# A change to a kernel

A Trainium2 kernel in raw Bass. Each change is traced through the code before it is run; then its result is given, and at the end why.

## The inputs

From the reference program:

~~~python
D_MODEL = 2048
BATCH = 1
SEQ = 256
DEPTH = 1
DEC_BATCH = 8
DEC_SEQ = 8
PAST_LEN = 1024
PAGE_SIZE = 128
ATT_HEADS = 8
HEAD_DIM = 128
ATT_W = ATT_HEADS * HEAD_DIM
SSM_W = D_MODEL - ATT_W
SSM_GROUP = 16
SSM_GROUPS = SSM_W // SSM_GROUP
SSM_STATE = 64
D_FF = 5632
CONV_W = 3
Q_BLOCK = 128
N_MOD = 6
IN_COLS = 3 * ATT_W + SSM_W + 2 * D_MODEL
DN_ALPHA = (2.0 * DEPTH) ** 0.25
DN_BETA = (8.0 * DEPTH) ** -0.25
LN_EPS = 1e-5
SB_BIAS_LO = -7.0
SB_BIAS_HI = -5.0
kernel_name = 'stick_breaking_s5_hybrid_step'
~~~

The reference program's inputs, by name, type and shape:

~~~text
x_prompt: float32 [1, 256, 2048]
x_sample: float32 [8, 8, 2048]
cache_k: float32 [1, 80, 128, 8, 128]
cache_v: float32 [1, 80, 128, 8, 128]
state_ssm_re: float32 [1, 8, 64, 64]
state_ssm_im: float32 [1, 8, 64, 64]
state_conv: float32 [1, 8, 2, 11264]
page_table: int32 [8, 8]
c_prompt: float32 [1, 2048]
c_sample: float32 [8, 2048]
w_ada: float32 [1, 2048, 12288]
b_ada: float32 [1, 12288]
w_in: float32 [1, 2048, 8192]
w_att_br: float32 [1, 1024, 2048]
w_ssm_br: float32 [1, 1024, 2048]
w_out: float32 [1, 2048, 2048]
sb_bias: float32 [1, 8]
ssm_a_re: float32 [1, 64, 64]
ssm_a_im: float32 [1, 64, 64]
ssm_log_dt: float32 [1, 64]
ssm_b_re: float32 [1, 64, 64, 16]
ssm_b_im: float32 [1, 64, 64, 16]
ssm_c_re: float32 [1, 64, 16, 64]
ssm_c_im: float32 [1, 64, 16, 64]
ssm_d: float32 [1, 1024]
w_glu: float32 [1, 1024, 1024]
b_glu: float32 [1, 1024]
ln1_g: float32 [1, 2048]
ln1_b: float32 [1, 2048]
w_up: float32 [1, 2048, 11264]
conv_w: float32 [1, 3, 11264]
conv_b: float32 [1, 11264]
w_down: float32 [1, 5632, 2048]
ln2_g: float32 [1, 2048]
ln2_b: float32 [1, 2048]
~~~

## The kernel

This version passes the check below. Parts that the changes do not touch are left out, as marked.

~~~python
import math
import concourse.bass as bass
from concourse import mybir
P = 128
F32 = mybir.dt.float32
F32R = mybir.dt.float32r
I32 = mybir.dt.int32
ALU = mybir.AluOpType
ACT = mybir.ActivationFunctionType
ds = bass.ds
D = 2048
NP = 256
SB, ST = 8, 8
T = NP + SB * ST
HEADS, HD = 8, 128
AW = HEADS * HD
SW = D - AW
GROUPS, GC, GS = 64, 16, 64
FF = 5632
PAGE, PAGES = 128, 8
KD = D // P
KA = AW // P
JF = FF // P
MODS = 6
NC = 1 + SB
CHUNK = 8
CP = NP // CHUNK
CT = CP + SB
GB = P // GC
# ... lines 30 to 37 left out
ROUND = 1.5 * 2.0 ** 23
PI_IN = 3.1415925
LOG_2 = (0.693359375, math.log(2.0) - 0.693359375)
# ... lines 41 to 46 stand in the diff
    def __init__(self, eng, sem):
        self.eng, self.sem, self.count, self.index = eng, sem, 0, None
    def begin(self, index, per_pass, first=0):
        self.index, self.per_pass, self.k, self.first = index, per_pass, 0, first
    def end(self, passes):
        assert self.k == self.per_pass, (self.k, self.per_pass)
        self.count, self.index = self.count + passes * self.per_pass, None
    def mark(self, instruction):
        instruction.then_inc(self.sem, 1)
# ... lines 56 to 59 left out
    def settle(self):
        at = self.count if self.index is None else self.index * self.per_pass + (self.count - self.first * self.per_pass + self.k)
        self.eng.wait_ge(self.sem, at)
    def step(self, instruction):
        self.mark(instruction)
        self.settle()
def hybrid_step(nc, x_prompt, x_sample, cache_k, cache_v, state_ssm_re, state_ssm_im, state_conv, page_table,
# ... lines 67 to 72 left out
    S = {}
    def sem(name):
        S[name] = nc.alloc_semaphore(name)
        return S[name]
    base = (nc.sbuf_base + 127) // 128 * 128
    def at(name, shape, offset, dtype=F32):
        return nc.alloc_sbuf_tensor_at(name, shape, dtype, offset=base + offset)
    CH = T * 4
    small, r_x, r_h = 0, 16384, 16384 + KD * CH
    r_ring = r_h + 2 * KD * CH
    r_split = r_ring + RING * KD * P * 4
    r_u = r_split + 4 * KD * P * 4
# ... lines 85 to 88 left out
    mod = at("mod", [P, MODS * KD, NC], small)
    par = at("par", [P, 256], small + 3456)
# ... lines 91 to 95 left out
    r_small2 = small + 7616
# ... lines 97 to 103 left out
    hH, hL = (at(n, [P, KD, T], r_h + i * KD * CH, F32R) for i, n in enumerate(("hH", "hL")))
# ... lines 105 to 130 left out
    a_raw = at("a_raw", [GROUPS, 2, P], r_tail + 2 * CH)
    log_dt = at("log_dt", [P, GROUPS], r_tail + 2 * CH + 1024)
    two_n = at("two_n", [P, GROUPS], r_tail + 2 * CH + 1280, I32)
# ... lines 134 to 140 stand in the diff
    stage = at("stage", [P, 3, AW], r_x)
    kstage = at("kstage", [P, 3, AW], r_h + 5 * AW * 4)
    vpage = [at(f"vpage{i}", [P, AW], r_ring + i * 4096) for i in range(PAGES)]
    kpage = [at(f"kpage{i}", [P, AW], o) for i, o in enumerate((*range(r_h, r_h + 5 * AW * 4, AW * 4), r_split, r_split + 4096, r_vtok + 2 * AW * 4))]
    kTp = [at(f"kTp{i}", [P, HEADS, PAGE], r_split + 8192 + i * 4096) for i in range(2)]
    HQ = HEADS * ST
# ... lines 147 to 158 left out
    U = at("U", [P, GROUPS, CT], r_ring)
    G = at("G", [P, 2, GROUPS, CT + 1], r_ring + 10240)
# ... lines 161 to 184 left out
    gl_part = at("gl_part", [P, T], r_h + 2 * CH)
    gate = [at(f"gate{i}", [P, T], r_tail + i * CH) for i in range(4)]
    part = [at(f"part{i}", [P, T], r_q + i * CH) for i in range(2)]
    mH, mL = (at(n, [P, KD, T], r_h + i * KD * CH, F32R) for i, n in enumerate(("mH", "mL")))
    centred_sq = at("centred_sq", [P, KD, T], r_u)
    mu, var, sd, rstd, newton = (at(n, [P, T], r_u + (KD + i) * CH) for i, n in enumerate(("mu", "var", "sd", "rstd", "newton")))
# ... lines 191 to 196 stand in the diff
    ext = [at(f"ext{i}", [P, EXT], r_f + i * EB) for i in range(4)]
    cvV, cvG = (at(n, [P, EXT], r_f + (4 + i) * EB) for i, n in enumerate(("cvV", "cvG")))
    prod = at("prod", [P, T], r_f + 6 * EB)
    rows_out = at("rows_out", [P, NC * 2, 2 * JF], r_f + 6 * EB + CH)
    rows_t = at("rows_t", [2 * JF, NC * 2, P], r_h)
    ytok = at("ytok", [P, 3, D], r_ring)
    bank = [nc.alloc_psum_tensor(f"bank{i}", [P, 512], F32) for i in range(8)]
    u_tok = nc.dram_tensor("u_tok", (T, SW), F32).ap()
    y_tok = nc.dram_tensor("y_tok", (T, SW), F32).ap()
    w1_d = nc.dram_tensor("w1_d", (BATCHES, P, GB * P), F32).ap()
# ... lines 207 to 212 stand in the diff
                 "w1_stored taps_stored p_stored zeros_stored h_ready hi_done split_done chunk_done  own_act "
                 "own_dve own_pool ytk_turned u_stored v_stored k_stored "
                 "head_staged pz_done  bias_landed carried p_exp_in p_ln p_s p_cs p_arg p_w p_pv att_p q_staged k_staged z_copied z_turned pv_rows o_act vnew_landed "
                 "k_flipped kt_dve kt_act scored s_e_in s_ln s_s s_r s_cs s_arg s_w s_pv att_s "
                 "ug_ready ug_dve ug_flipped swap_ready half_ready u_ready g_done g_read h0_landed scanned "
                 "x_spilled y_done y_read state_stored ytk_landed y_pre y_gelu y_ready "
                 "s_ready m_ready x_pre mean_done centred squared var_done var_ready "
                 "sd_ready rstd_ready scaled modulated h2_hi normed h2_ready conv_landed halo conv_ev gelu_done f_ready ext_read "
                 "rows_stored y_out angle_ready c_ready bias_spread").split():
        sem(name)
    ring_landed = [sem(f"ring_landed{i}") for i in range(RING)]
    gate_stored, gate_landed = ([sem(f"{n}{i}") for i in range(4)] for n in ("gate_stored", "gate_landed"))
    pring_landed = [sem(f"pring_landed{i}") for i in range(2)]
    uraw_landed, w1_landed, kt_landed, pt_landed, y_stored = ([sem(f"{n}{i}") for i in range(2)] for n in (
# ... lines 227 to 232 stand in the diff
    MERGE, OUT = GLU + KA, GLU + KA + 2 * KD
    FFN = OUT + KD
    stages = [("glu", GLU, KA // 4, [KA] * 4), ("merge", MERGE, KD // 2, [KA] * 4),
              ("out", OUT, KD // 4, [KD] * 4)]
# ... lines 237 to 248 stand in the diff
        return [block_of(x) for x in units_of[n] if x % UNITS == UNITS - 1]
    SLOT0 = PROJ + KA
    IN0, SWAP, SCAN0, FIN, OUT0 = 4, 9, 12, 19, 20
    SWAPS = [(n, min(n + 12, GROUPS)) for n in range(0, GROUPS, 12)]
    n0, j0 = FFN, 0
    for q, nj in enumerate(QUARTERS):
        stages.append((f"up{q}", n0, nj // 2, [KD] * 4))
        stages.append((f"down{q}", n0 + 2 * nj, KD // 4, [nj] * 4))
        n0, j0 = n0 + 2 * nj + KD, j0 + nj
    ks_of = {s[0]: s[3] for s in stages}
    first_of = {s[0]: s[1] for s in stages}
# ... lines 260 to 262 left out
    w_ada_d = w_ada[0].rearrange("(u k p) c -> u p k c", p=P, u=UNITS)
# ... lines 264 to 266 left out
    w_out_d = w_out[0].rearrange("(k p) c -> p k c", p=P)
    w_up_d = w_up[0].rearrange("(k p) c -> p k c", p=P)
    w_down_d = w_down[0].rearrange("(k p) c -> p k c", p=P)
    def wide(t):
        return t[:].rearrange("p k c -> p (k c)").rearrange("p (k c) -> p k c", c=BLOCK)
    def alone(eng):
        eng.sem_inc(S["carried"], 1)
    def passes(eng, stage, own, per_pass, body):
        n = passes_of[stage]
        with eng.Fori(0, n - 1) as i:
            if own:
                own.begin(i, per_pass)
            body(i, ks_of[stage])
            if own:
                own.end(n - 1)
        body(n - 1, ks_of[next_of[stage]] if stage in next_of else None)
# ... lines 283 to 306 left out
        for first, dst in ((0, stage), (3 * KA, vtok), (2 * KA, kstage)):
# ... lines 308 to 318 left out
        for first in (0, 4, 8):
            part_ = sources[first:first + 4]
            yield [(s, P) for s in part_], GROUPS, fin[:, first:first + len(part_), :]
    def conv_state_turns():
        for first in range(0, SB * 2, 4):
            yield ([(conv_raw[:, first + r, :], 2 * JF) for r in range(4)], P, conv_st[:, first:first + 4, :])
    def rows_out_turns():
        for first in range(0, NC * 2, 4):
# ... lines 327 to 338 left out
    with block:
        @block.sync
        def _(sp):
            sp.dma_start(crows[0:1, :], c_prompt).then_inc(S["c_landed"], 16)
            sp.dma_start(crows[1:NC, :], c_sample).then_inc(S["c_landed"], 16)
            def load(n, s, K, src):
                sp.wait_ge(S["split_done"], n + 1)
                alone(sp)
                sp.dma_start(ring[s][:, 0:K, :], src).then_inc(ring_landed[s], 16)
# ... lines 348 to 367 left out
            def column(n):
# ... lines 369 to 435 left out
            sp.wait_ge(S["chunk_done"], 2 + GLU)
# ... lines 437 to 457 left out
            sp.wait_ge(S["state_stored"], 64)
# ... lines 459 to 463 left out
            def glu_weights(m):
                sp.dma_start(gring[m % RING][:], w_glu_d[:, :, m * P:(m + 1) * P]).then_inc(ring_landed[m % RING], 16)
# ... lines 466 to 470 left out
            for m in range(RING, KA):
                sp.wait_ge(S["split_done"], GLU + m + 1)
                glu_weights(m)
            sp.wait_ge(S["pv_rows"], SB + 1)
            def merge_loads(i):
                for cc in range(4):
                    load(i * 4 + (MERGE + cc), cc, KA, (w_ssm_d if cc % 2 else w_att_d)[:, :, ds((i * 2 + cc // 2) * P, P)])
                    sp.wait_ge(acc_free[cc % 2], i * 2 + (nth_pair(MERGE) + cc // 2))
                    alone(sp)
                    sp.dma_start(gate[cc][:], gates_d[ds(i * 2 + (cc // 2 + cc % 2 * KD), 1)].rearrange("o p t -> (o p) t")).then_inc(gate_landed[cc], 16)
            merge_loads(0)
            sp.wait_ge(S["split_done"], RING + MERGE)
# ... lines 483 to 497 stand in the diff
                n0 = first_of[f"down{q}"]
                with sp.Fori(0, KD // 4) as i:
                    for cc in range(4):
                        load(i * 4 + (n0 + cc), cc, nj, w_down_d[:, j0:j0 + nj, ds((i * 4 + cc) * P, P)])
                j0 += nj
            sp.wait_ge(S["flips_read"], 60)
# ... lines 504 to 506 left out
            for n in range(4):
                sp.wait_ge(S["flips_read"], 63 + 3 * n)
# ... lines 509 to 514 left out
        def _(pool):
# ... lines 516 to 518 left out
            g.memset(c_cols[:], 0.0).then_inc(S["c_zeroed"], 1)
# ... lines 520 to 535 left out
            own.mark(g.affine_select(out=mn, in_=mn, compare_op=ALU.is_gt, fill=-1.0, base=0,
                                     pattern=[[0, HEADS], [1, ST]], channel_multiplier=-1))
            own.step(g.affine_select(out=sign[:, 0:1], in_=sign[:, 0:1], compare_op=ALU.is_gt, fill=-1.0, base=GS,
# ... lines 539 to 545 stand in the diff
                def blocks(z):
                    return z[:].rearrange("p g (s n) -> p g s n", n=GC)
                pool.wait_ge(S["w_flipped"], i + 1)
                for z, power, rows in ((V, revs[0], bb1), (VT, revs[1], bb2)):
                    own.mark(g.tensor_tensor(blocks(z), power[:, gs, :].unsqueeze(3).to_broadcast([P, GB, CHUNK, GC]),
# ... lines 551 to 596 left out
            for b in range(BATCHES):
# ... lines 598 to 600 left out
                for gg in range(POOL_GROUPS):
                    last = g.tensor_copy(Ug[b % 2][:, gg, :].rearrange("c (s n) -> c s n", n=GC), Uraw[b % 4][:, :, gg * GC:(gg + 1) * GC])
# ... lines 603 to 619 left out
            for o, r, b in ((ssm_re_prompt, 0, 0), (ssm_im_prompt, 1, 0), (ssm_re_sample, 0, 1), (ssm_im_sample, 1, 1)):
                n = SB if b else 1
                pool.dma_start(o[0].rearrange("b g p -> g b p"), fin[:, b:b + n, r * GS:(r + 1) * GS]).then_inc(S["state_stored"], 16)
# ... lines 623 to 628 left out
            pool.wait_ge(S["chunk_done"], 2 + GLU)
# ... lines 630 to 636 left out
            for q in range(ST):
                last = g.tensor_copy(bias_q[:].rearrange("p (h q) -> p h q", q=ST)[:, :, q], bias_h[:])
            last.then_inc(S["bias_spread"], 1)
            pool.wait_ge(S["flips_read"], f + 11 + 6)
            store_rows(v_prompt[0, 0].rearrange("t h d -> t (h d)"), v_sample[0].rearrange("b t h d -> (b t) (h d)"), vtok, "v_stored")
            pool.wait_ge(S["flips_read"], f + 11 + 12)
# ... lines 643 to 665 left out
            with pool.Fori(1, SB) as i:
                own.begin(i, 8, first=1)
                attend(i)
                own.end(SB - 1)
# ... lines 670 to 675 stand in the diff
            j0 = 0
            done = 0
            for q, nj in enumerate(QUARTERS):
                with pool.Fori(0, nj // 2) as i:
                    own.begin(i, 8)
                    for cc in range(4):
                        block_no = i * 2 + (j0 + cc // 2 + (cc % 2) * JF)
# ... lines 683 to 686 left out
                        g.tensor_copy(tail[:, :, 0:2], conv_st[:, :, ds(block_no, 1)].rearrange("p (b i) o -> p b (i o)", b=SB)).then_inc(S["halo"], 1)
                        pool.wait_ge(S["conv_ev"], n + 1)
                        own.mark(g.tensor_copy(rows_out[:, 0:2, ds(block_no, 1)], ext[cc][:, NP:NP + 2].unsqueeze(2)))
                        pool.wait_ge(acc_free[cc % 2], i * 2 + (nth_pair(first_of[f"up{q}"]) + cc // 2 + 2))
# ... lines 691 to 703 left out
        def _(pe):
            t = nc.tensor
            turned = [0]
            def turn(turns, ready=None):
                for n, (sources, rows, _) in enumerate(turns):
                    if ready and n in ready:
                        ready[n]()
                    if turned[0] >= 4:
                        pe.wait_ge(S["flips_read"], turned[0] - 3)
                    b, c = bank[4 + turned[0] % 4], 0
                    for src, w in sources:
                        k = src.shape[0]
                        last = t.transpose(b[0:rows, c:c + w], src, ident[0:k, 0:k])
                        c += w
                    last.then_inc(S["flipped"], 1)
                    turned[0] += 1
            pe.sem_inc(S["ada_turned"], 1)
            pe.sem_inc(S["chunk_done"], 2)
            pe.sem_inc(S["unit_done"], RING)
# ... lines 723 to 730 left out
            def ada_unit(s, landed, block_no, unit):
                pe.wait_ge(ring_landed[s], landed)
                if unit == 0:
                    pe.wait_ge(S["ada_copied"], block_no + 1)
                    alone(pe)
                for k in range(UNITS):
# ... lines 737 to 742 stand in the diff
                for c in range(BLOCK // P):
                    last = t.matmul(bank[3][:, c * NC:(c + 1) * NC], ada_rows[:, c * P:(c + 1) * P], add_up[:], start=True, stop=True)
                last.then_inc(S["ada_turned"], 1)
            def ada_block(n):
                for u in range(UNITS):
                    ada_unit(u, n * 16 + 16, n, u)
                ada_turn(n)
            pe.wait_ge(S["c_ready"], 1)
# ... lines 751 to 760 left out
            def state_weights(b):
# ... lines 762 to 765 left out
                for gg in range(GB):
                    last = t.matmul(bank[6][:, gg * GC:(gg + 1) * GC], V[:, gg, :],
                                    c1[:, ds(b * GB + gg, 1), :].rearrange("p o n -> p (o n)"), start=True, stop=True)
                last.then_inc(S["w_flipped"], 1)
            def product(n, cc, K, half_n, high, low, ready=None, first=0, end=None, weights=None):
                if first == 0:
                    pe.wait_ge(S["split_done"], n + (1 + RING))
# ... lines 773 to 775 left out
                for k in range(first, end or K):
                    if ready and k % ready[2] == 0:
                        pe.wait_ge(ready[0], ready[1] + k // ready[2] + 1)
                    t.matmul(acc, a[:, k, :], high[:, k, :], start=(k == 0), stop=False)
                    t.matmul(acc, a[:, k, :], low[:, k, :], start=False, stop=False)
                    last = t.matmul(acc, b[:, k, :], high[:, k, :], start=False, stop=(k == K - 1))
                if end is None:
                    last.then_inc(S["chunk_done"], 1)
            def products(i, n0, cc, K, high, low, ready=None):
                product(i * 4 + (n0 + cc), cc, K, i * 2 + (nth_pair(n0) + cc // 2), high, low, ready)
# ... lines 786 to 789 left out
            def flip_in(b):
# ... lines 791 to 794 left out
                for gg in range(GB):
                    last = t.transpose(bank[4 + b % 2 * 3][:, gg * CT:(gg + 1) * CT], Ug[b % 2][:, gg, :], ident[0:CT, 0:CT])
                last.then_inc(S["ug_flipped"], 1)
            def into_state(b):
# ... lines 799 to 801 left out
                for gg in range(GB):
                    last = t.matmul(bank[5 + b % 2][:, gg * CT:(gg + 1) * CT], W1[b % 2][:, gg, :], U[:, b * GB + gg, :], start=True, stop=True)
# ... lines 804 to 811 left out
            def out_of_state(b):
# ... lines 813 to 817 left out
                for gg in range(GB):
                    o = bank[4 + 2 * e + gg // 4][0:CT, (gg % 4) * P:(gg % 4 + 1) * P]
                    t.matmul(o.rearrange("c (s n) -> c s n", n=GC), U[:, b * GB + gg, :], Kt[e][:, :, gg * GC:(gg + 1) * GC], start=True, stop=False)
                    last = t.matmul(o, G[:, 0, b * GB + gg, 0:CT], Pt[e][:, gg, :], start=False, stop=True)
# ... lines 822 to 869 left out
            def attend(i, front=True, back=True):
                j = i - 1
                def flip(p):
# ... lines 873 to 875 left out
                    for h in range(HEADS):
                        last = t.transpose(bank[flip_banks[p % 2][h // 4]][:, (h % 4) * P:(h % 4 + 1) * P], kpage[p][:, h * HD:(h + 1) * HD], ident[:])
                    last.then_inc(S["k_flipped"], 1)
                def score(n, m):
# ... lines 880 to 885 left out
                    for hh in range(HEADS // 2):
                        for parity in range(2):
                            for f in range(2):
                                quad = 2 * parity + f
                                last = t.matmul(bank[7][quad * QUAD:(quad + 1) * QUAD, m * PAGE:(m + 1) * PAGE],
# ... lines 891 to 893 left out
                def turn_scores():
                    pe.wait_ge(S["z_copied"], j + 2)
                    alone(pe)
                    for m in range(PAGES // 2):
                        last = t.transpose(bank[3][:, m * P:(m + 1) * P], z_rows[:, m * PAGE:(m + 1) * PAGE], ident[:])
# ... lines 899 to 920 left out
                def outputs():
# ... lines 922 to 934 left out
                    for f in range(2):
                        last = t.matmul(bank[5][f * QUAD:(f + 1) * QUAD, :], se[0:ST, PAGES, f * QUAD:(f + 1) * QUAD],
                                        vnew[:, f * 512:(f + 1) * 512], start=False, stop=True)
                    last.then_inc(S["pv_rows"], 1)
                def turn_outputs():
# ... lines 940 to 944 left out
                    for hh in range(HEADS // 2):
                        last = t.matmul(of_head(bank[4][:, 512 - HQ:512], hh), o_rows[:, hh * HD:(hh + 1) * HD],
                                        of_head(o_sel[:], hh), start=True, stop=True)
                    last.then_inc(S["s_pv"], 1)
                def turn_y(c):
# ... lines 950 to 953 left out
                    for tt in range(3):
                        rows = min(P, T - tt * P)
                        last = t.transpose(bank[y_banks[c % 4]][:, tt * P:tt * P + rows], ytk[0:rows, tt, c * P:(c + 1) * P], ident[0:rows, 0:rows])
# ... lines 957 to 1005 left out
            passes(pe, "merge", None, 0, lambda i, _: [products(i, MERGE, cc, KA, *operands[cc % 2]) for cc in range(4)])
            def mean_of_four(nth, four):
                for k in range(four * FOUR, four * FOUR + FOUR):
                    pe.wait_ge(S["x_pre"], KD * nth + k + 2)
# ... lines 1010 to 1023 stand in the diff
            def rows_turns():
                pe.wait_ge(S["own_pool"], rows_copied[0])
                turn(rows_out_turns())
            def variance(nth):
                for k in range(KD):
# ... lines 1029 to 1047 stand in the diff
                            products(i, first_of[f"up{q}"], cc, KD, hH, hL)
# ... lines 1049 to 1055 stand in the diff
            turn(y_turns(), {3 * n: lambda n=n: pe.wait_ge(S["normed"], 4 * (n + 1)) for n in range(4)})
        @block.scalar
        def _(act):
            a = nc.scalar
            own = Own(act, S["own_act"])
            act.sem_inc(S["ada_copied"], 1)
# ... lines 1062 to 1067 left out
            act.wait_ge(S["c_landed"], 32)
# ... lines 1069 to 1072 left out
            act.dma_start(log_dt[:], ssm_log_dt.to_broadcast([P, GROUPS])).then_inc(S["ssm_landed"], 16)
            act.dma_start(xrows[:, 0:2, :], x_prompt[0].rearrange("(t p) d -> p t d", p=P)).then_inc(S["x_landed"], 16)
            act.dma_start(xrows[0:SB * ST, 2, :], x_sample.rearrange("b t d -> (b t) d")).then_inc(S["x_landed"], 16)
            act.dma_start(bias_h[:], sb_bias.to_broadcast([P, HEADS])).then_inc(S["bias_landed"], 16)
            def split_high(n, cc, K, n4):
                act.wait_ge(ring_landed[cc], n4 * 16 + 16)
                act.wait_ge(S["chunk_done"], n + 1)
                a.activation(wH[cc % 2][:, 0:K, :], ring[cc][:, 0:K, :], ACT.Copy).then_inc(S["hi_done"], 1)
            def split_proj(n, e, landed):
                act.wait_ge(pring_landed[e], landed)
                act.wait_ge(S["chunk_done"], n + 1)
                a.activation(wH[e][:], pring[e][:], ACT.Copy).then_inc(S["hi_done"], 1)
            def split_ahead(i, n0, cc, next_ks, own_ks):
                c = cc + 2
                if c < 4:
                    split_high(i * 4 + (n0 + c), c, own_ks[c], i + nth_round(n0))
                elif next_ks:
                    split_high(i * 4 + (n0 + c), c - 4, next_ks[c - 4], i + (nth_round(n0) + 1))
# ... lines 1091 to 1093 left out
            def wait_product(i, n0, cc):
                act.wait_ge(S["chunk_done"], i * 4 + (n0 + cc + 3))
            def copy_rows(n, block_no):
                act.wait_ge(S["unit_done"], n + (1 + RING))
                act.wait_ge(S["ada_turned"], block_no + 1)
                a.activation(ada_rows[:], bank[2][:], ACT.Copy).then_inc(S["ada_copied"], 1)
# ... lines 1100 to 1122 left out
            def read_y(b):
# ... lines 1124 to 1127 left out
                for g8 in range(GB):
                    last = a.activation(Yt[e][:, :, g8, :], bank[4 + 2 * e + g8 // 4][0:CT, (g8 % 4) * P:(g8 % 4 + 1) * P]
# ... lines 1130 to 1166 left out
            def attend(i, front=True, back=True):
# ... lines 1168 to 1191 left out
                def copy_outputs():
                    act.wait_ge(S["pv_rows"], j + 2)
                    a.activation(o_rows[:], bank[5][:], ACT.Copy).then_inc(S["o_act"], 1)
# ... lines 1195 to 1227 left out
            for m in range(KA):
                act.wait_ge(S["chunk_done"], GLU + m + 3)
                if m >= 2:
                    act.wait_ge(S["s_ready"], m - 1)
                a.activation(gl_gate[m % 2][:], bank[m % 2][:, 0:T], ACT.Sigmoid,
                             bias=par[:, P + 120 + m:P + 121 + m]).then_inc(acc_free[m % 2], 1)
                if m + 2 < KA:
                    split_glu(m + 2)
# ... lines 1236 to 1242 stand in the diff
                    a.activation(centred_sq[:, k, :], xT[:, k, :], ACT.Square).then_inc(S["squared"], 1)
                act.wait_ge(S["var_ready"], nth + 1)
                a.activation(sd[:], var[:], ACT.Sqrt).then_inc(S["sd_ready"], 1)
            def gain(k, nth, g0, b0, ready):
                act.wait_ge(S["scaled"], KD // FOUR * nth + k // FOUR + 1)
# ... lines 1248 to 1253 stand in the diff
                act.wait_ge(S["scaled"], four + 1)
                for k in range(four * FOUR, four * FOUR + FOUR):
                    own.mark(a.activation(centred_sq[:, k, 0:NP], xT[:, k, 0:NP], ACT.Identity, scale=mod[:, SC2 + k, 0:1], bias=mod[:, SH2 + k, 0:1]))
# ... lines 1257 to 1262 stand in the diff
                def up_pass(i, next_ks, n0=n0, conv=conv, q=q):
                    for cc in range(4):
                        wait_product(i, n0, cc)
                        act.wait_ge(S["halo"], i * 4 + (conv + cc + 1))
                        b = bank[cc % 2]
                        a.activation(ext[cc][:, 2:2 + NP], b[:, 0:NP], ACT.Copy).then_inc(S["conv_ev"], 1)
                        tail = ext[cc][:, NP + 2:EXT].rearrange("p (b t) -> p b t", b=SB)
                        a.activation(tail[:, :, 2:2 + ST], samples(b), ACT.Copy).then_inc(acc_free[cc % 2], 1)
# ... lines 1271 to 1276 left out
                n0 = first_of[f"down{q}"]
                passes(act, f"down{q}", None, 0,
                       lambda i, ks, n0=n0, q=q: [split_ahead(i, n0, cc, ks, ks_of[f"down{q}"]) for cc in range(4)])
# ... lines 1280 to 1283 left out
        def _(dve):
# ... lines 1285 to 1289 left out
            dve.sem_inc(S["split_done"], RING)
# ... lines 1291 to 1295 left out
            def read_turns(turns):
                for sources, rows, dst in turns:
                    dve.wait_ge(S["flipped"], flips[0] + 1)
                    src = bank[4 + flips[0] % 4][0:rows, 0:width(sources)]
                    if len(dst.shape) == 3:
                        src = src.rearrange("p (a b) -> p a b", a=dst.shape[1])
                    v.tensor_copy(dst, src).then_inc(S["flips_read"], 1)
                    flips[0] += 1
# ... lines 1304 to 1313 left out
            dve.sem_inc(S["c_ready"], 1)
# ... lines 1315 to 1332 left out
            SH1, SC1, G1, SH2, SC2, G2 = (m * KD for m in range(MODS))
# ... lines 1334 to 1358 left out
            def step(ins):
                own.mark(ins)
                own.settle()
                steps[0] += 1
                if steps[0] in pieces:
                    for n in pieces.pop(steps[0]):
                        with_block(n)
# ... lines 1366 to 1450 left out
            def split_ahead(i, n0, cc, next_ks, own_ks):
                c = cc + 2
                if c < 4:
                    split_low(i * 4 + (n0 + c), c, own_ks[c])
                elif next_ks:
                    split_low(i * 4 + (n0 + c), c - 4, next_ks[c - 4])
# ... lines 1457 to 1461 left out
            def gather(b):
                dve.wait_ge(uraw_landed[b // 2 % 2], b // 4 * 32 + 32)
                dve.wait_ge(S["ug_flipped"], b + 1)
                for gg in range(POOL_GROUPS, GB):
                    last = v.tensor_copy(Ug[b % 2][:, gg, :].rearrange("c (s n) -> c s n", n=GC), Uraw[b % 4][:, :, gg * GC:(gg + 1) * GC])
# ... lines 1467 to 1507 left out
            def state_slot(s):
# ... lines 1509 to 1513 left out
                if s == 2:
                    read_turns(state_turns())
                    dve.wait_ge(S["flips_read"], flips[0])
# ... lines 1517 to 1537 left out
                if s == FIN:
                    read_turns(final_state_turns())
                    dve.wait_ge(S["flips_read"], flips[0])
                    v.tensor_copy(G[:, 0, :, CP:CT], h0[:, 0]).then_inc(S["scanned"], 1)
            for n in range(GLU):
                if n + 2 < GLU:
                    split_proj(n + 2, n % 2)
                for block_no in blocks_done(n):
                    ada_out(block_no, block_no)
                if n == SLOT0 - 1:
                    for m in range(4):
# ... lines 1549 to 1557 stand in the diff
            dve.wait_ge(S["bias_spread"], 1)
            new = sS[:, PAGES, :]
            def split_glu(m):
                dve.wait_ge(S["hi_done"], GLU + m + 1)
                v.tensor_tensor(gL[m % 2][:], gring[m % RING][:], gH[m % 2][:].bitcast(F32), SUB).then_inc(S["split_done"], 1)
# ... lines 1563 to 1672 left out
            def merge_pass(i, next_ks):
                for cc in range(4):
# ... lines 1675 to 1677 left out
                    dve.wait_ge(S["m_ready"], i * 2 + (h + 1))
                    v.tensor_tensor(part[cc % 2][:], bank[cc % 2][:, 0:T], gate[cc][:], MUL).then_inc(acc_free[cc % 2], 1)
                    split_ahead(i, MERGE, cc, next_ks, ks_of["merge"])
                    if cc % 2:
# ... lines 1682 to 1685 left out
                        v.tensor_tensor(mL[:, ds(i * 2 + h, 1), :], part[0][:].unsqueeze(1), mH[:, ds(i * 2 + h, 1), :].bitcast(F32), SUB).then_inc(S["m_ready"], 1)
            dve.wait_ge(S["s_ready"], KA)
            passes(dve, "merge", own, 4, merge_pass)
            def residual(src, m, gain, ready, free=None, r=res[0], normed=False):
# ... lines 1690 to 1703 left out
                v.scalar_tensor_tensor(out=x, in0=x, scalar=scale, in1=r[:], op0=MUL, op1=ADD).then_inc(ready, 1)
            def columns(first):
                return par[:, first:first + KD].unsqueeze(2).to_broadcast([P, KD, NC])
            shifted = centred_sq[:, 0, 0:KD * NC].rearrange("p (k c) -> p k c", c=NC)
            own.step(v.tensor_tensor(shifted, mod[:, SC2:SC2 + KD, :], columns(112), MUL))
            own.mark(v.tensor_tensor(mod[:, SH2:SH2 + KD, :], mod[:, SH2:SH2 + KD, :], shifted, ADD))
            own.step(v.tensor_tensor(mod[:, SC2:SC2 + KD, :], mod[:, SC2:SC2 + KD, :], columns(96), MUL))
# ... lines 1711 to 1720 stand in the diff
                    split_ahead(i, OUT, cc, next_ks, ks_of["out"])
            passes(dve, "out", own, 4, out_pass)
            def layer_norm(nth):
                dve.wait_ge(S["mean_done"], nth + 1)
# ... lines 1725 to 1727 left out
                dve.wait_ge(S["var_done"], nth + 1)
                v.tensor_scalar(var[:], bank[3][:, 0:T], EPS, None, ADD).then_inc(S["var_ready"], 1)
                dve.wait_ge(S["sd_ready"], nth + 1)
# ... lines 1731 to 1737 left out
            def scale_four(four):
                x4 = xT[:, four * FOUR:four * FOUR + FOUR, :]
                v.tensor_tensor(x4, x4, rstd[:].unsqueeze(1).to_broadcast([P, FOUR, T]), MUL).then_inc(S["scaled"], 1)
            for four in range(KD // FOUR + 1):
# ... lines 1742 to 1750 left out
                if four:
                    tiles_ = slice(first - FOUR, first)
                    dve.wait_ge(S["h2_hi"], four)
                    v.tensor_tensor(hL[:, tiles_, :], centred_sq[:, tiles_, :], hH[:, tiles_, :].bitcast(F32), SUB).then_inc(S["h2_ready"], 1)
                    dve.wait_ge(S["h2_ready"], four)
            done, pairs = 0, 0
            j0 = 0
            for q, nj in enumerate(QUARTERS):
                n0 = first_of[f"up{q}"]
                def up_pass(i, next_ks):
                    for cc in range(4):
# ... lines 1762 to 1767 left out
                        dve.wait_ge(acc_free[cc % 2], i * 2 + (nth_pair(n0) + cc // 2 + 2))
# ... lines 1769 to 1774 left out
                        if cc % 2:
                            j = i * 2 + cc // 2
                            dve.wait_ge(S["gelu_done"], i * 2 + (pairs + cc // 2 + 1))
                            dve.wait_ge(S["f_ready"], i * 2 + (pairs + cc // 2 + 1))
                            own.mark(v.tensor_tensor(prod[:, 0:NP], cvV[:, 0:NP], cvG[:, 0:NP], MUL))
                            own.step(v.tensor_tensor(samples(prod[:]), late(cvV), late(cvG), MUL))
# ... lines 1781 to 1786 stand in the diff
                def down_pass(i, next_ks):
                    if q == len(QUARTERS) - 1 and type(i) is int:
                        read_turns(rows_out_turns())
                    for cc in range(4):
                        dve.wait_ge(S["chunk_done"], i * 4 + (n0 + cc + 3))
# ... lines 1792 to 1796 left out
                        if q == len(QUARTERS) - 1:
                            dve.wait_ge(acc_free[cc % 2], i * 2 + (nth_pair(n0) + cc // 2 + 2))
# ... lines 1799 to 1814 left out
def kernel(**inputs):
# ... lines 1816 to 1820 left out
    for name in _INS:
        a = np.ascontiguousarray(inputs[name])
        arrays[f"in_{name}"] = a
        args.append(nc.dram_tensor(f"in_{name}", a.shape, mybir.dt.from_np(a.dtype), kind="ExternalInput").ap())
    for i, shape in enumerate(_OUTS):
        args.append(nc.dram_tensor(f"out_{i}", shape, F32, kind="ExternalOutput").ap())
# ... lines 1827 to 1829 left out
~~~

## The check

Each version is built for the chip and then run in the instruction-level simulator with its race detector on. The run must end, and the outputs must be finite and agree with the reference within bounds. A version can fail by a data race, a semaphore race, a deadlock, NaN or inf, wrong values, a read of memory that it has not written, or a refusal by the build. The simulator fills memory that was never written with NaN and refuses most reads of bytes that still belong to an earlier tile.

## Change 1, to the kernel above

~~~diff
--- before.py
+++ after.py
@@ -41,6 +41,7 @@
 RING = 4
 BLOCK = 512
 KSLOTS = PAGES
+LATE = 3
 QUAD = 32
 FOUR = 4
 class Own:
@@ -134,7 +135,7 @@
     modulated = [at(f"modulated{i}", [P, T], r_tail + i * CH) for i in range(2)]
     c_cols = at("c_cols", [P, KD, QUAD], r_small2)
     ada_rows = at("ada_rows", [P, BLOCK], r_small2 + 2048)
-    add_up = at("add_up", [P, NC], r_small2 + 4096)
+    add_up = at("add_up", [P, NC], small + 16192)
     pows = [at(f"pow{n}", [P, GROUPS, CHUNK + 1], r_u + i * 2304) for i, n in enumerate(("R", "I"))]
     revs = [at(f"rev{n}", [P, GROUPS, CHUNK], o) for n, o in (("R", r_u + 4608), ("I", r_more))]
     vtok = at("vtok", [P, 3, AW], r_vtok)
@@ -191,6 +192,10 @@
     res = [at(f"res{i}", [P, T], r_u + (KD + 5 + i) * CH) for i in range(2)]
     conv_raw = at("conv_raw", [2 * JF, SB * 2, P], r_u + (KD + 7) * CH)
     conv_st = at("conv_st", [P, SB * 2, 2 * JF], r_small2)
+    r_late = r_u + (KD + 7) * CH + SB * 2 * P * 4
+    late_rows = [at(f"late_rows{i}", [P, BLOCK], r_late + i * BLOCK * 4) for i in range(2)]
+    c_late = at("c_late", [P, KD, QUAD], r_late + 4096)
+    late_w = [at(f"late_w{i}", [P, KD, P], r_late + 6144 + i * KD * P * 4) for i in range(LATE)]
     fH, fL = (at(n, [P, QUARTERS[0], T], r_u + i * QUARTERS[0] * CH, F32R) for i, n in enumerate(("fH", "fL")))
     yacc = at("yacc", [P, KD, T], r_u + 24 * CH)
     r_f, EB = r_u + 40 * CH, (EXT * 4 + 31) // 32 * 32
@@ -207,6 +212,7 @@
     p_d = nc.dram_tensor("p_d", (BATCHES, P, GB * P), F32).ap()
     x_d = nc.dram_tensor("x_d", (P, KD * T), F32).ap()
     gates_d = nc.dram_tensor("gates_d", (2 * KD, P, T), F32).ap()
+    c_d = nc.dram_tensor("c_d", (P, KD * QUAD), F32).ap()
     taps_d = nc.dram_tensor("taps_d", (P + 112, SW), F32).ap()
     for name in ("c_landed x_landed params_landed ssm_landed pages_landed silu_ready c_zeroed unit_done ident_ready consts_ready "
                  "flipped flips_read ada_copied ada_turned ada_mod prep_act prep_dve v_ready w_flipped w_read "
@@ -227,6 +233,7 @@
         "uraw_landed", "w1_landed", "kt_landed", "pt_landed", "y_stored"))
     kpage_landed = [sem(f"kpage_landed{i}") for i in range(KSLOTS)]
     vpage_landed = [sem(f"vpage_landed{i}") for i in range(PAGES)]
+    late_landed = [sem(f"late_landed{i}") for i in range(LATE)]
     acc_free = [sem(f"acc_free{i}") for i in range(2)]
     UNITS = D // BLOCK
     GATES, PROJ, GLU = 0, 2 * KD, 4 * KA + 2 * KD
@@ -237,12 +244,15 @@
     def nth_pair(n):
         return n // 2
     def nth_round(n):
-        return (n - GLU) // RING + MODS * UNITS
+        return (n - GLU) // RING + (MODS - 1) * UNITS
     UNITS1 = 2 * UNITS * UNITS
     units_of = []
     for n in range(GLU):
         first = units_of[-1].stop if n else 0
-        units_of.append(range(first, first + ((2, 2, 1, 1)[n % 4] if n < PROJ else 2 if n < PROJ + KA else 0)))
+        units_of.append(range(first, first + (1 if n < PROJ else 2 if n < PROJ + KA else 0)))
+    LATE_UNIT0 = UNITS1 + units_of[-1].stop
+    LATE_BLOCK0 = LATE_UNIT0 // UNITS
+    LATE_UNITS = UNITS * UNITS
     def block_of(x):
         return 2 * UNITS + x // UNITS
     def blocks_done(n):
@@ -483,15 +493,39 @@
             sp.dma_start(xT[:].rearrange("p k t -> p (k t)"), x_d).then_inc(S["x_landed"], 16)
             with sp.Fori(1, KD // 2) as i:
                 merge_loads(i)
-            with sp.Fori(0, KD // 4) as i:
-                for cc in range(4):
-                    load(i * 4 + (OUT + cc), cc, KD, w_out_d[:, :, ds((i * 4 + cc) * P, P)])
+            def load_late(k):
+                if k >= LATE:
+                    sp.wait_ge(S["unit_done"], RING + LATE_UNIT0 + (k - LATE + 1))
+                block_no = LATE_BLOCK0 + k // UNITS
+                sp.dma_start(wide(late_w[k % LATE]), w_ada_d[k % UNITS][:, :, block_no * BLOCK:(block_no + 1) * BLOCK]).then_inc(late_landed[k % LATE], 16)
+            for n in range(KD):
+                if n == 4:
+                    sp.wait_ge(S["m_ready"], KD + 1)
+                    sp.wait_ge(S["zeros_stored"], 32)
+                    sp.dma_start(c_late[:].rearrange("p k c -> p (k c)"), c_d).then_inc(S["c_landed"], 16)
+                    for k in range(LATE):
+                        load_late(k)
+                if n >= 10:
+                    load_late(n - 7)
+                load(OUT + n, n % 4, KD, w_out_d[:, :, n * P:(n + 1) * P])
             sp.wait_ge(S["m_ready"], KD + 1)
             sp.dma_start(conv_raw[:], state_conv[0].rearrange("b i (r c) -> r (b i) c", c=P)).then_inc(S["conv_landed"], 16)
             j0 = 0
             for q, nj in enumerate(QUARTERS):
                 n0 = first_of[f"up{q}"]
-                with sp.Fori(0, nj // 2) as i:
+                ahead = 2 if q == 0 else 0
+                for n in range(4 * ahead):
+                    column = (n // 2) * P + (n % 2) * FF
+                    if n < 2:
+                        load_late(n + 9)
+                    load(n0 + n, n % 4, KD, w_up_d[:, :, column:column + P])
+                    if n == 4:
+                        for k in range(11, 14):
+                            load_late(k)
+                    if n == 5:
+                        for k in range(14, LATE_UNITS):
+                            load_late(k)
+                with sp.Fori(ahead, nj // 2) as i:
                     for cc in range(4):
                         column = (j0 + cc // 2) * P + (cc % 2) * FF
                         load(i * 4 + (n0 + cc), cc, KD, w_up_d[:, :, ds(i * (2 * P) + column, P)])
@@ -539,7 +573,9 @@
                                      pattern=[[0, 1]], channel_multiplier=-1))
             g.tensor_scalar(sign[:, 1:2], sign[:, 0:1], -1.0, None, ALU.mult).then_inc(S["consts_ready"], 1)
             pool.dma_start(taps_d[P:P + 112], zeros[:]).then_inc(S["zeros_stored"], 16)
-            pool.wait_ge(S["zeros_stored"], 16)
+            pool.wait_ge(S["c_ready"], 1)
+            pool.dma_start(c_d, c_cols[:].rearrange("p k c -> p (k c)")).then_inc(S["zeros_stored"], 16)
+            pool.wait_ge(S["zeros_stored"], 32)
             pool.wait_ge(S["prep_dve"], 1)
             def state_weights(i):
                 gs = ds(i * GB, GB)
@@ -670,6 +706,7 @@
             attend(SB, front=False)
             pool.wait_ge(S["flips_read"], f + 18 + 2 + 3 + 4)
             pool.wait_ge(S["h2_ready"], KD // FOUR)
+            pool.wait_ge(S["unit_done"], RING + LATE_UNIT0 + LATE_UNITS)
             for e in ext:
                 own.mark(g.memset(e[:, 0:2], 0.0))
             own.settle()
@@ -737,6 +774,24 @@
                     last = t.matmul(bank[2][k * QUAD:(k + 1) * QUAD, :], c_cols[:, unit * UNITS + k, :], wide(ring[s])[:, k, :],
                                     start=(unit == 0), stop=(unit == UNITS - 1))
                 last.then_inc(S["unit_done"], 1)
+            def late_unit(k):
+                block_no, unit = k // UNITS, k % UNITS
+                if k == 0:
+                    pe.wait_ge(S["c_landed"], 48)
+                pe.wait_ge(late_landed[k % LATE], k // LATE * 16 + 16)
+                if unit == 0 and block_no >= 2:
+                    pe.wait_ge(S["ada_copied"], LATE_BLOCK0 + block_no)
+                    pe.wait_ge(S["flips_read"], turned[0])
+                for q in range(UNITS):
+                    last = t.matmul(bank[4 + block_no % 2][q * QUAD:(q + 1) * QUAD, :], c_late[:, unit * UNITS + q, :], wide(late_w[k % LATE])[:, q, :],
+                                    start=(unit == 0), stop=(unit == UNITS - 1))
+                last.then_inc(S["unit_done"], 1)
+            def late_turn(block_no):
+                pe.wait_ge(S["ada_copied"], LATE_BLOCK0 + block_no + 2)
+                for c in range(BLOCK // P):
+                    first = (block_no * UNITS + c) * NC
+                    last = t.matmul(bank[6][:, first:first + NC], late_rows[block_no % 2][:, c * P:(c + 1) * P], add_up[:], start=True, stop=True)
+                last.then_inc(S["ada_turned"], 1)
             def ada_turn(block_no):
                 pe.wait_ge(S["ada_copied"], block_no + 2)
                 pe.wait_ge(S["ada_mod"], block_no + 1)
@@ -1010,14 +1065,13 @@
                     last = t.matmul(bank[2][:, 0:T], mean_of[:], xT[:, k, :], start=(k == 0), stop=(k == KD - 1))
                 if four == KD // FOUR - 1:
                     last.then_inc(S["mean_done"], 1)
-            def stage_with_mean(nth, n0, K, high, low, ready, between):
-                for i in range(KD // FOUR):
-                    for cc in range(4):
-                        products(i, n0, cc, K, high, low, ready if i == 0 and cc == 0 else None)
-                    if i:
-                        mean_of_four(nth, i - 1)
-                    if i == KD // FOUR - 2:
-                        between()
+            def stage_with_mean(nth, n0, K, high, low, ready, behind):
+                for n in range(KD):
+                    products(n // 4, n0, n % 4, K, high, low, ready if n == 0 else None)
+                    if n % 4 == 3 and n > 3:
+                        mean_of_four(nth, n // 4 - 1)
+                    if n in behind:
+                        behind[n]()
             def conv_turns():
                 pe.wait_ge(S["conv_landed"], 16)
                 turn(conv_state_turns())
@@ -1029,19 +1083,29 @@
                     pe.wait_ge(S["squared"], KD * nth + k + 1)
                     last = t.matmul(bank[3][:, 0:T], mean_of[:], centred_sq[:, k, :], start=(k == 0), stop=(k == KD - 1))
                 last.then_inc(S["var_done"], 1)
-            stage_with_mean(0, OUT, KD, mH, mL, (S["m_ready"], 1, 1), conv_turns)
+            stage_with_mean(0, OUT, KD, mH, mL, (S["m_ready"], 1, 1), {12: conv_turns} | {3 + k: lambda k=k: late_unit(k) for k in range(2 * UNITS)})
+            late_unit(8)
+            late_unit(9)
             mean_of_four(0, KD // FOUR - 1)
+            late_unit(10)
             variance(0)
-            def dense(n0, n, K, high, low, ready):
+            for block_no in range(2):
+                late_turn(block_no)
+            for k in range(11, LATE_UNITS):
+                late_unit(k)
+            late_turn(2)
+            def dense(n0, n, K, high, low, ready, behind=None):
                 for cc in range(4):
                     products(0, n0, cc, K, high, low, ready if cc == 0 else None)
+                if behind:
+                    behind()
                 with pe.Fori(1, n) as i:
                     for cc in range(4):
                         products(i, n0, cc, K, high, low)
             down = 0
             for q, nj in enumerate(QUARTERS):
                 if q == 0:
-                    dense(first_of["up0"], nj // 2, KD, hH, hL, (S["h2_ready"], 0, FOUR))
+                    dense(first_of["up0"], nj // 2, KD, hH, hL, (S["h2_ready"], 0, FOUR), lambda: late_turn(3))
                 else:
                     with pe.Fori(0, nj // 2) as i:
                         for cc in range(4):
@@ -1049,7 +1113,7 @@
                 if q < len(QUARTERS) - 1:
                     dense(first_of[f"down{q}"], KD // 4, nj, fH, fL, (S["f_ready"], down + 1, 1))
                 else:
-                    stage_with_mean(1, first_of[f"down{q}"], nj, fH, fL, (S["f_ready"], down + 1, 1), rows_turns)
+                    stage_with_mean(1, first_of[f"down{q}"], nj, fH, fL, (S["f_ready"], down + 1, 1), {11: rows_turns})
                 down += nj
             mean_of_four(1, KD // FOUR - 1)
             variance(1)
@@ -1236,7 +1300,18 @@
                 else:
                     split_high(MERGE + m + 2 - KA, m + 2 - KA, KA, nth_round(MERGE))
             passes(act, "merge", None, 0, lambda i, ks: [split_ahead(i, MERGE, cc, ks, ks_of["merge"]) for cc in range(4)])
-            passes(act, "out", None, 0, lambda i, ks: [split_ahead(i, OUT, cc, ks, ks_of["out"]) for cc in range(4)])
+            def late_copy(block_no):
+                act.wait_ge(S["unit_done"], RING + LATE_UNIT0 + (block_no + 1) * UNITS)
+                if block_no >= 2:
+                    act.wait_ge(S["ada_turned"], LATE_BLOCK0 + block_no)
+                a.activation(late_rows[block_no % 2][:], bank[4 + block_no % 2][:], ACT.Copy).then_inc(S["ada_copied"], 1)
+            def out_pass(i, ks):
+                if type(i) is int:
+                    late_copy(0)
+                    late_copy(1)
+                for cc in range(4):
+                    split_ahead(i, OUT, cc, ks, ks_of["out"])
+            passes(act, "out", None, 0, out_pass)
             def layer_norm(nth, g0, b0):
                 for k in range(KD):
                     act.wait_ge(S["centred"], KD * nth + k + 1)
@@ -1248,6 +1323,7 @@
                 a.activation(xT[:, k, :], xT[:, k, :], ACT.Identity, scale=par[:, g0 + k:g0 + k + 1],
                              bias=par[:, b0 + k:b0 + k + 1]).then_inc(ready, 1)
             layer_norm(0, 96, 112)
+            late_copy(2)
             SH2, SC2 = 3 * KD, 4 * KD
             for four in range(KD // FOUR):
                 tiles = slice(four * FOUR, four * FOUR + FOUR)
@@ -1257,6 +1333,7 @@
                 own.settle()
                 act.wait_ge(S["modulated"], four + 1)
                 a.activation(hH[:, tiles, :], centred_sq[:, tiles, :], ACT.Copy).then_inc(S["h2_hi"], 1)
+            late_copy(3)
             conv = 0
             for q, nj in enumerate(QUARTERS):
                 n0 = first_of[f"up{q}"]
@@ -1549,9 +1626,9 @@
                         dve.wait_ge(gate_stored[m], 16 * (2 * KD // 4))
                 if n >= SLOT0:
                     state_slot(n - SLOT0)
-            dve.wait_ge(S["ada_mod"], 1 + MODS * UNITS)
+            dve.wait_ge(S["ada_mod"], 1 + LATE_BLOCK0)
             own.mark(v.tensor_scalar(mod[:, G1:G1 + KD, :], mod[:, G1:G1 + KD, :], 1.0, None, ADD))
-            own.step(v.tensor_scalar(mod[:, SC2:, :], mod[:, SC2:, :], 1.0, None, ADD))
+            own.step(v.tensor_scalar(mod[:, SC2:SC2 + KD, :], mod[:, SC2:SC2 + KD, :], 1.0, None, ADD))
             read_turns(rows[6:])
             dve.wait_ge(S["u_stored"], 32)
             dve.wait_ge(S["bias_landed"], 16)
@@ -1711,10 +1788,10 @@
             own.step(v.tensor_scalar(par[:, 96:128], par[:, 96:128], ALPHA, None, MUL))
             dve.wait_ge(S["x_landed"], 48)
             def out_pass(i, next_ks):
-                if type(i) is int:
-                    dve.wait_ge(S["state_stored"], 64)
-                    read_turns(conv_state_turns())
                 for cc in range(4):
+                    if cc == 1 and type(i) is int:
+                        dve.wait_ge(S["state_stored"], 64)
+                        read_turns(conv_state_turns())
                     dve.wait_ge(S["chunk_done"], i * 4 + (OUT + cc + 3))
                     dve.wait_ge(S["x_pre"], i * 4 + (cc + 1))
                     residual(bank[cc % 2][:, 0:T], i * 4 + cc, G1, S["x_pre"], (acc_free[cc % 2], i * 2 + (nth_pair(OUT) + cc // 2 + 2)))
@@ -1781,6 +1858,11 @@
                             own.step(v.tensor_copy(fH[:, ds(j, 1), :], prod[:].unsqueeze(1)))
                             v.tensor_tensor(fL[:, ds(j, 1), :], prod[:].unsqueeze(1), fH[:, ds(j, 1), :].bitcast(F32), SUB).then_inc(S["f_ready"], 1)
                 passes(dve, f"up{q}", own, 14, up_pass)
+                if q == 0:
+                    dve.wait_ge(S["ada_turned"], LATE_BLOCK0 + LATE_UNITS // UNITS + 1)
+                    own.step(v.tensor_tensor(mod[:, G2:G2 + KD, :], bank[6][:, 0:KD * NC].rearrange("p (m c) -> p m c", c=NC),
+                                             par[:, G2:G2 + KD].unsqueeze(2).to_broadcast([P, KD, NC]), ADD))
+                    own.step(v.tensor_scalar(mod[:, G2:G2 + KD, :], mod[:, G2:G2 + KD, :], 1.0, None, ADD))
                 done += 2 * nj
                 pairs += nj
                 n0 = first_of[f"down{q}"]
~~~

### Trace

1. The hunks in order.
- `LATE = 3`.
- `add_up` moves to small+16192.
- New SBUF: `late_rows`, `c_late`, `late_w` from `r_late`.
- New DRAM `c_d`; new semaphores `late_landed`.
- `nth_round` uses 5*UNITS; `units_of` is cut; LATE constants added.
- SP: `load_late` calls inside unrolled "out" loads and the first two up0 passes.
- Pool: stores `c_cols` to `c_d`, `zeros_stored` goes to 32; waits `unit_done` before the `ext` memsets.
- PE: `late_unit` (banks 4, 5), `late_turn` (bank 6), `stage_with_mean` by product with a `behind` table, `conv_turns` after product 12.
- Act: `late_copy` of four blocks.
- DVE: `ada_mod` wait 21, the +1 on `mod[:, SC2:, :]` now covers SC2 alone, conv turns read at `cc == 1`, G2 formed after up0.

2. Constants. KD=16, KA=8, so PROJ=32, GLU=64, MERGE=72, OUT=104, FFN=120, UNITS=4, UNITS1=32. `units_of` gives 32 + 8*2 = 48, so LATE_UNIT0=80 and LATE_BLOCK0=20. Each ring slot has taken 20 unit loads, which equals `(MODS - 1) * UNITS` = 20. Blocks 20 to 23 are columns 10240 to 12287, exactly modulation 5, G2. SC2 is blocks 16 to 19, still early. The `ada_mod` wait of 1+20 matches the removed four blocks.

3. Space. CH=1280. `r_late` is r_u+29440+8192 = r_u+37632. `late_rows` ends at 41728, `c_late` at 43776, `late_w` at 68352. r_u is 16384+20480+40960+32768+32768 = 143360, so the end is 211712 plus the base, 1280 below the 212992 usable. The base value is not printed, so the total cannot be finished; `r_tail` is also left out, so whether `modulated` overlaps `late_w` is open. `add_up` at 16192 needs 36 bytes and ends at 16228, under 16384. Its old place, r_small2+4096, lies inside the 5632 bytes of `conv_st`, and the late turns need it, so the move serves a purpose.

4. Reuse of the late area. `yacc` (r_u+30720 to 51200) and `ext`, `cvV`, `prod`, `rows_out` (from r_u+51200) overlap it. Does `ext` get written while `late_w` is still being read? Pool waits `RING + LATE_UNIT0 + LATE_UNITS` = 100 before the memset, and Act waits `halo`, which Pool raises later. That closes it for `ext` and what follows. `yacc` belongs to down0, after `late_turn(3)` on PE.

5. `c_cols` is stored after `c_ready`, and SP waits `zeros_stored` 32, the full sum of both stores, before loading `c_late`; PE waits `c_landed` 48. As the Trainium skill's page on DMA says, only the full count means that the data landed, and each of these waits is for the full sum. Pool's own wait on `zeros_stored`, in the diff, is for 32 too; other waits on it, if any, are not printed.

6. Deadlock on SP. `load_late(3)` at n=10 waits unit 0, which follows product 3; the preceding load(OUT+9) needs split OUT+5, which needs product OUT+3. `load_late(7)` at n=14 waits unit 4, after product 7. `load_late(8)` at n=15 waits unit 5, after product 8. In up0, load(FFN+4) needs split FFN+0, made in the last "out" pass; `load_late(11)` waits unit 8; 14 and 15 wait units 11 and 12, which PE reaches after `variance(0)` once the copies are made. No cycle shows.

7. Act in "out": passes run i = 0..2 in the loop, then i = 3 as an int, where `late_copy(0)` and `late_copy(1)` stand before the splits. They wait `unit_done` 88 and 92, that is units 3 and 7, issued after products 6 and 10. Splits up to OUT+13 were made in pass i = 2. No hang.

8. Late counts. `ada_copied` starts at 1 and is 21 after the twenty early blocks. `late_unit(8)` waits 22 (block 0 copied out of bank 4) and unit 12 waits 23 (block 1 copied out of bank 5); both also wait `flips_read` at `turned[0]`. `late_turn(0)` waits 22. `late_copy(2)` waits `ada_turned` 22, which is `late_turn(0)` done, before reusing `late_rows[0]`. The late tiles are well guarded against the later late tiles.

9. Banks 4 and 5 against the transposes. `turn` writes `bank[4 + turned[0] % 4]`, and `conv_state_turns` yields 16/4 = 4 turns, so banks 4, 5, 6 and 7 are each written once. `conv_turns` runs after product 12. Blocks 0 and 1 were finished in banks 4 and 5 by unit 7, after product 10. Must Act have read them by then?

10. What PE waits for before those transposes: `conv_landed` 16, and in `turn` `flips_read` at `turned[0] - 3`, the DVE reads of earlier turns. Neither names `ada_copied`. The late copies raise only `ada_copied`, which PE next awaits in `late_unit(8)`, after the whole stage.

11. Is there an indirect order? Product 12 waits split OUT+12, whose high part Act made in pass i = 2, `cc == 2`, ahead of `late_copy`. The first split behind the copies is OUT+14, at i = 3, `cc == 0`, which no product before 14 needs. `conv_landed` comes from SP after load(OUT+15), which needs split OUT+11 and, through `load_late(8)`, unit 5. `x_pre` for `mean_of_four(0, 1)` and (0, 0) comes from DVE residuals of earlier products. None passes through `late_copy`.

12. DVE now takes the conv turns at `cc == 1`, after `split_ahead` for OUT+14, whose `hi_done` follows the copies. So DVE's reads come after Act's copies. The four PE turns do not need those reads: each of four turns looks back four turns, to reads of an earlier group. The write of bank 4 or 5 therefore remains unordered with Act's `a.activation(late_rows[...], bank[4 + block_no % 2][:], ACT.Copy)`.

13. The left-out lines 773 to 775 of `product` could only carry an ordering if they waited on Act's copies or on something that follows them; the free count for bank 0 at product 12 comes from DVE's product 10. The Trainium skill's PSUM page says that a TensorE write and a ScalarE read of one bank and quadrant at once is an error, and the transposes reach the same rows.

14. Remaining places. `par[:, G2:G2 + KD]` is columns 80 to 95, untouched by the scaling of 96 to 128. Bank 6 is written by `late_turn` after the conv reads were awaited in `late_unit(8)`. DVE reads it at `ada_turned` 25, which is 1+20+4.

15. Weighing. Counts, rounds and reuse close, and values would often come right since the copies are likely early. The unordered pair is Act's reads of banks 4 and 5 against the conv transposes, which hold on every schedule for a detector of orderings. The forecast is a data race in PSUM.

Verdict before the run: it fails with a data race (chance of passing: 27 in 100).

### Result

The version failed with a data race.

~~~text
PsumBankConflict: PSUM bank conflict (core 0): PE WRITE(bank4) and the earlier Activation READ(bank4) both use PSUM bank 4, partitions 0-31, and nothing orders them: the earlier instruction is Activation instruction #470 and engine PE is only synchronized with Activation instructions through #468.
Prior Instruction I-13476 : ACT Activation wait:S[unit_done]>=88 out=[dt.float32@late_rows0_221_set:[[512, 128], [1, 512]]] in=[dt.float32@bank4_set:[[512, 128], [1, 512]], 0, 1, 0] func=ActivationFunctionType.Copy  update:S[ada_copied]++1
Current Instruction I-9573 :  PE Matmult wait:S[flips_read]>=49 out=[dt.float32@bank4_set:[[512, 128], [1, 88]]] in=[dt.float32@ident_52_set:[[128, 88], [1, 88]], dt.float32@conv_raw_219_set+512:[[2048, 88], [1, 128]]] start_tensor_calc=True stop_tensor_calc=True is_transpose=True tile_size=(128, 128) tile_position=(0, 0) 
~~~

## Trying a fix

Step 12 found this fault: the message's PE transpose of `conv_raw` into bank 4 is unordered with Activation instruction #470, `late_copy(0)`. Awaiting `flips_read` 49 gives no order. PE must await both copies: `ada_copied` at 1 + 20 + 2 = 23, also covering bank 5.

~~~diff
--- before.py
+++ after.py
@@ -1075,4 +1075,5 @@
             def conv_turns():
                 pe.wait_ge(S["conv_landed"], 16)
+                pe.wait_ge(S["ada_copied"], LATE_BLOCK0 + 3)
                 turn(conv_state_turns())
             def rows_turns():
~~~

The wait puts both Act reads before the transposes of all four turns. No cycle shows: the copies need units 3 and 7, behind products 6 and 10, and Act's splits through OUT+13, which need no product past OUT+11. The later writes of the late units and late turns to banks 4 to 6 are held by `flips_read` and `ada_copied`, and DVE's G2 read of bank 6 by `ada_turned`. What remains is a fault the first one hid, perhaps in `r_tail` or another left-out layout line. Chance of passing: 79 in 100.

The patched version passed the check.

The run confirms that Act's reads of banks 4 and 5 now precede the conv transposes and that the wait does not hang; the patched version was not run on a chip. The patch cures the fault. It gives up an overlap: PE holds the transposes and product 13 behind both copies, and the bank 4 transposes also wait for the bank 5 copy. No second place to mend shows.

## Why change 1 failed

The case turns on a rule of the Trainium skill's PSUM page: a TensorE write and a ScalarE read of one bank and quadrant must not overlap. Before the change, no late copy read banks 4 and 5 during this stage; the removed blocks went through `bank[2]`, and the kernel passed with the waits that it had. A chip is exposed too, by collision or by an overwritten block if Act runs late (not run).

The trace in hindsight. The forecast was right, by the real cause, and steps 9 to 12 decided it.

Step 13 rests on left-out lines 773 to 775; the message settles that they do not order PE behind the copy. Step 3 left the base and `r_tail` open; the patched version passed with the same layout, so the build has room and the check found no fault there. The expectation in step 15 that values often come right is a guess, not run. The trace named no second fault, and the run of the patched version showed none.

To carry over. When a change gives PSUM banks a new user on PE with a reader on another engine, list every later PE write to those banks in the quadrants that the reader reads, and check that each is ordered behind that reader, by its own semaphore or by a wait that follows from it; a wait on the bank's older reader does not cover it.
